# A change to a kernel

A Trainium2 kernel in raw Bass. Each change is traced through the code before it is run; then its result is given, and at the end why.

## The inputs

From the reference program:

~~~python
D_MODEL = 1024
BATCH = 1
SEQ = 256
DEPTH = 1
GDN_HEADS = 8
GDN_DK = 128
GDN_DV = 128
GDN_CONV = 4
GDN_CHUNK = 64
DIL_PATTERN = ((128, 1), (512, 4), (2048, 16))
DIL_HEADS_PER_GROUP = 4
DIL_HD = 128
DIL_BLOCK = 128
N_EXPERTS = 64
TOP_K = 8
N_GROUPS = 8
TOPK_GROUPS = 4
D_EXPERT = 256
D_SHARED = 256
ROUTE_SCALE = 2.5
MOE_TOKEN_BLOCK = 512
EPS = 1e-6
GDN_QK_W = GDN_HEADS * GDN_DK
GDN_V_W = GDN_HEADS * GDN_DV
N_DIL_GROUPS = len(DIL_PATTERN)
DIL_HEADS = N_DIL_GROUPS * DIL_HEADS_PER_GROUP
DIL_W = DIL_HEADS * DIL_HD
DIL_OUT_W = DIL_HEADS_PER_GROUP * DIL_HD
SPLIT_WIDTHS = (GDN_QK_W, GDN_QK_W, GDN_V_W, GDN_V_W, GDN_HEADS, GDN_HEADS,
                DIL_W, DIL_W, DIL_W, D_MODEL, D_MODEL)
IN_W = sum(SPLIT_WIDTHS)
SPLIT_OFFSETS = tuple(sum(SPLIT_WIDTHS[:i + 1]) for i in range(len(SPLIT_WIDTHS) - 1))
DEPTH_2 = 2
N_MIXERS = 2
N_META = 16
N_HEADS = 8
HEAD_DIM = D_MODEL // (2 * N_HEADS)
V_DIM = 2 * HEAD_DIM
CONV_WIDTH = 3
CONV_GROUPS = 8
def setup_inputs(seed=0):
    out = dict(first_inputs(seed))
    for name, value in second_inputs(seed + 1).items():
        if name != "x":
            out[name + "_2"] = value
    return out
def setup_inputs(seed=0):
    import zlib
    import numpy as np
    out = dict(_drawn_inputs(seed))
    spreads = {}
    factors = {'dil_q_norm_g': 3.562, 'dil_k_norm_g': 3.084}
    for name, (base, spread) in spreads.items():
        noise = np.random.default_rng([zlib.crc32(name.encode()), seed]).standard_normal(out[name].shape)
        drawn = base * np.exp(spread * noise) if base else spread * noise
        out[name] = __import__('jax').numpy.asarray(drawn.astype(out[name].dtype))
    for name, factor in factors.items():
        out[name] = (out[name] * factor).astype(out[name].dtype)
    return out
~~~

## The kernel

This version passes the check below. Parts that the changes do not touch are left out, as marked.

~~~python
from contextlib import ExitStack
import concourse.bass as bass
import numpy as np
from concourse import mybir
ALU = mybir.AluOpType
ACT = mybir.ActivationFunctionType
AX = mybir.AxisListType
F32 = mybir.dt.float32
F32R = mybir.dt.float32r
P = 128
D = 1024
KB = 8
T = 256
META = 16
L = T + META
NH = 8
NSLOT = 4
NG = 3
NE = 64
DFF = 4096
EPS = 1e-6
BIG = 1e30
LAM0 = 0.2
RAW = 4
SMALL = [("c", 8), ("b_ada", 48), ("g_mix", 8), ("g_ffn", 8), ("conv", 96), ("gdn_g", 1),
         ("dq_g", 1), ("dk_g", 1), ("norm2", 64), ("conv2", 24), ("subln", 1),
         ("a_log", 8), ("dt", 8), ("rbias", 64)]
LEVELS = [1, 2, 4, 8, 16, 32, 64]
CONST = {"cn": [("ident", 128), ("ones", 128), ("tri", 128), ("eps", 1)],
# ... lines 30 to 32 left out
def columns(table):
    at, out = 0, {}
    for name, n in table:
        out[name] = (at, n)
        at += n
    return out, at
# ... lines 39 to 42 left out
    def low(a, b, s):
        return (a // (2 * s) == b // (2 * s)) & (a // s % 2 == 1) & (b // s % 2 == 0)
    def dil(q, k, g):
        dist = q - k
        ok = (dist >= 0) & ((dist <= 128) if g == 0 else (dist % (4 if g == 1 else 16) == 0))
        return np.where(ok, 0.0, -BIG)
    def away(q0, nk):
        dist = (i + q0) - np.arange(nk)[None, :]
        return np.where(dist >= 0, -dist, -BIG)
# ... lines 52 to 58 left out
class Tok:
    def __init__(self, q, n):
        self.q, self.n, self.used = q, n, False
class Queue:
    def __init__(self, name, sem):
        self.name, self.sem, self.ops = name, sem, []
    def add(self, fn, waits):
        t = Tok(self, len(self.ops))
        for w in waits:
            if w is not None:
                w.used = True
        self.ops.append((fn, [w for w in waits if w is not None], t))
        return t
    def number(self):
        n = 0
        for _, _, t in self.ops:
            if t.used and t.q is self:
                n += 1
            t.value = n
    def emit(self, eng):
        seen = {}
        for fn, waits, t in self.ops:
# ... lines 81 to 92 left out
class DmaLine:
    def __init__(self, sem):
        self.sem, self.count = sem, 0
    def start(self, queue, out, in_, waits):
        self.count += 16
        t = Tok(self, self.count)
        t.value = self.count
        queue.add(lambda e: e.dma_start(out, in_).then_inc(self.sem, 16), waits)
        return t
class Buf:
    def __init__(self, ap):
        self.ap, self._free, self.held = ap, [], False
    def __getitem__(self, k):
        return self.ap[k]
    @property
    def free(self):
        return self._free
    @free.setter
    def free(self, toks):
        self._free, self.held = list(toks), False
class Ring:
    def __init__(self, aps):
        self.bufs, self.n = [Buf(a) for a in aps], 0
    def take(self):
        for _ in self.bufs:
            b = self.bufs[self.n % len(self.bufs)]
            self.n += 1
            if not b.held:
                b.held = True
                return b
        raise AssertionError("every buffer is held")
def stream_plan():
    out = [("w_ada", n) for n in range(8)]
    for p in range(4):
        for j, n in enumerate((p, 4 + p, 8 + p, 12 + p)):
            out += [("w_in", n), ("w_ada", 8 + 4 * p + j)]
    out += [("w_in", n) for n in range(34, 42)]
    out += [("w_in", 16 + n + o) for o in range(2) for n in range(0, 18, 2)]
    out += [("w_up_gdn", n) for n in range(4)] + [("w_up_dil", n) for n in range(2)] + [("w_out", n) for n in range(4)]
    for e in range(NE + 1):
        out += [("w_eg", e), ("w_eu", e)]
        if e:
            out.append(("w_ed", e - 1))
    out.append(("w_ed", NE))
    for p in range(4):
        out += [("w_in2", p), ("w_in2", 4 + p), ("w_in2", 8 + p)]
    for i in range(2):
        out += [("w_out2", 4 * i + n) for n in range(4)]
        out += [("w_up2", 16 * i + n) for n in range(16)] + [("w_down2", 16 * i + n) for n in range(16)]
        if i == 0:
            out += [("w_in2", 12 + 4 * j + p) for p in range(4) for j in range(3)]
    return out
def weave(mains, side, num, den):
    n = 0
    mains = list(mains)
    while mains:
        for g in list(mains):
            if next(g, mains) is mains:
                mains.remove(g)
                continue
            n += num
            while n >= den:
                n -= den
                next(side, None)
def drain(g):
    for _ in g:
        pass
def program(nc, ins, out):
# ... lines 161 to 163 left out
    with ctx:
        def sb(name, cols, dt=F32, scope=ctx):
            return scope.enter_context(nc.sbuf_tensor(name, [P, cols], dt))
        def sbr(name, cols, scope=ctx):
            return sb(name + "_h", cols, F32R, scope)[:, :], sb(name + "_l", cols, F32R, scope)[:, :]
        def sem(name):
            return ctx.enter_context(nc.semaphore(name))
        pe, act, dve, pool, sp = (Queue(n, sem("s_" + n)) for n in ("pe", "act", "dve", "pool", "sp"))
        psum = [ctx.enter_context(nc.psum_tensor(f"ps{i}", [P, 512], F32)) for i in range(8)]
        raw = sb("wraw", RAW * 2048)
        sm_t = sb("sm", nsm)
        cn_t = sb("cn", ncn)
        R = sb("R", KB * L)[:, :].rearrange("p (k t) -> p k t", k=KB)
        HH, HL = (a.rearrange("p (k t) -> p k t", k=KB) for a in sbr("H", KB * L))
        YR = sbr("Y", KB * L)
        wpair = [sbr(f"w{i}", 2048) for i in range(2)]
        def sm(name, a=0, n=None):
            o, w = SM[name]
            return sm_t[:, o + a:o + a + (w - a if n is None else n)]
        def cn(name, a=0, n=None):
            o, w = CN[name]
            return cn_t[:, o + a:o + a + (w - a if n is None else n)]
        ident, ones = cn("ident"), cn("ones")
        def fetch(name, scope, waits):
            table, total = columns(CONST[name])
            t_ = sb("k" + name, total, scope=scope)
            def get(n):
                o, w = table[n]
                return t_[:, o:o + w]
            get.tok = DmaLine(sem("s_" + name)).start(sp, t_[:, :], ins[name], waits)
            return get
        def fetch_all(name, cols, scope, waits):
            t_ = sb("k" + name, cols, scope=scope)[:, :]
            return t_, DmaLine(sem("s_" + name)).start(sp, t_, ins[name], waits)
        misc = [DmaLine(sem(f"s_m{i}")) for i in range(4)]
        t_sm = misc[1].start(act, sm_t[:, :], ins["small"], [])
        t_x = misc[2].start(act, R, ins["x"], [])
        t_cn = misc[0].start(act, cn_t[:, :], ins["cn"], [])
        plan = stream_plan()
        lines = [DmaLine(sem(f"s_w{i}")) for i in range(RAW)]
        raws = [Buf(raw[:, i * 2048:(i + 1) * 2048]) for i in range(RAW)]
        state = {"at": 0, "loaded": 0, "split": 0, "pairs": 0, "used": 0}
        units = {}
        def source(name, n):
            if n == NE and name in ("w_eg", "w_eu", "w_ed"):
                return ins[{"w_eg": "w_sg", "w_eu": "w_su", "w_ed": "w_sd"}[name]]
            return ins[name][n]
        class Unit:
            pass
        def f32(ap):
            return ap.bitcast(F32)
        def weights(*key):
            halve()
            n = state["at"]
            assert plan[n] == key, (plan[n], key)
            state["at"] += 1
            while state["loaded"] < min(len(plan), n + RAW):
                m = state["loaded"]
                b = raws[m % RAW]
                u = units[m] = Unit()
                u.raw, u.k = b, b.ap.rearrange("p (k n) -> p k n", k=KB)
                u.tok = lines[m % RAW].start(sp, b.ap, source(*plan[m]), b.free)
                state["loaded"] += 1
            m = state["split"]
            while m < min(len(plan), n + RAW) and n >= 7:
                if plan[m][0] != "w_ada":
                    if state["pairs"] - state["used"] == 2:
                        break
                    u = units[m]
                    i = state["pairs"] % 2
                    state["pairs"] += 1
                    u.h, u.l = wpair[i]
                    before = pair_free[i]
                    th = copy(act, u.h, u.raw.ap, [u.tok] + before)
                    u.i = i
                    rest.append((u, th, before))
                m += 1
            state["split"] = m
            return units.pop(n)
        pair_free = [[], []]
        rest = []
        def halve():
            while rest:
                u, th, before = rest.pop(0)
                u.split = tt(dve, u.l, u.raw.ap, f32(u.h), ALU.subtract, [th] + before)
                u.raw.free = [u.split]
        def used_up(u, t):
            if hasattr(u, "i"):
                pair_free[u.i] = [t]
                state["used"] += 1
            else:
                u.raw.free = [t]
        def block_of(u, k, c0, n=P, parts=KB):
            w = 2048 // parts
            return u.h[:, k * w + c0:k * w + c0 + n], u.l[:, k * w + c0:k * w + c0 + n]
        def mm(out_ap, pairs, waits, start=True, stop=True, skip=False):
            def f(e):
                n = len(pairs)
                for i, (a, b) in enumerate(pairs):
                    r = e.matmul(out_ap, a, b, start=start and i == 0, stop=stop and i == n - 1,
                                 skip_group_check=skip)
                return r
            return pe.add(f, waits)
        def mm3(out_ap, pairs, waits, start=True, stop=True, skip=False):
            ab = []
            for (ah, al), (bh, bl) in pairs:
                ab += [(ah, bh), (ah, bl), (al, bh)]
            return mm(out_ap, ab, waits, start, stop, skip)
        def two(pair, *idx):
            return pair[0][idx], pair[1][idx]
        def tr(out_ap, in_ap, waits, n=P):
            return pe.add(lambda e: e.transpose(out_ap, in_ap, cn_t[0:n, CN["ident"][0]:CN["ident"][0] + n]), waits)
        def actf(o, i, func, waits, **kw):
            return act.add(lambda e: e.activation(o, i, func, **kw), waits)
        def tt(q, o, a, b, op, waits):
            return q.add(lambda e: e.tensor_tensor(o, a, b, op), waits)
        def ts(q, o, a, s1, s2, op0, op1, waits):
            if s2 is None:
                return q.add(lambda e: e.tensor_scalar(o, a, s1, None, op0), waits)
            return q.add(lambda e: e.tensor_scalar(o, a, s1, s2, op0, op1), waits)
        def stt(o, a, s, b, op0, op1, waits):
            return dve.add(lambda e: e.scalar_tensor_tensor(out=o, in0=a, scalar=s, in1=b, op0=op0, op1=op1), waits)
        def copy(q, o, a, waits):
            if q is act:
                return actf(o, a, ACT.Copy, waits)
            return q.add(lambda e: e.tensor_copy(o, a), waits)
        def recip(o, a, waits):
            return dve.add(lambda e: e.reciprocal(o, a), waits)
        def memset(q, o, v, waits):
            return q.add(lambda e: e.memset(o, v), waits)
        def rmax(o, a, ax, waits):
            return dve.add(lambda e: e.tensor_reduce(o, a, ax, ALU.max), waits)
        banks = Ring([p[:, :] for p in psum])
        eps = cn("eps")
        s1r = Ring([sb(f"st{i}", 512)[:, :] for i in range(4)])
        def rstd(src, n, scale, waits):
            b = s1r.take()
            t1 = actf(b[:, 0:n], src, ACT.Sqrt, list(waits) + b.free + [t_cn], bias=eps, scale=scale)
            t2 = recip(b[:, 0:n], b[:, 0:n], [t1])
            return b, t1, t2
        def split(oh, ol, src, waits, low=pool):
            th = copy(act, oh, src, waits)
            return tt(low, ol, src, f32(oh), ALU.subtract, [th] + list(waits))
        sqr = Ring([sb(f"sq{i}", 512)[:, :] for i in range(3)])
        tfr = Ring([sb(f"tf{i}", 512)[:, :] for i in range(3)])
        class Stats:
            def __init__(self, n):
                self.bk, self.n, self.k = banks.take(), n, 0
            def add(self, a, tok):
                s, n, k = sqr.take(), self.n, self.k
                w = [tok] + s.free
                if k % 3 == 0:
                    t = actf(s[:, 0:n], a, ACT.Square, w)
                else:
                    t = tt(pool if k % 3 == 2 else dve, s[:, 0:n], a, a, ALU.mult, w)
                self.t = mm(self.bk[:, 0:n], [(ones, s[:, 0:n])], [t, t_cn] + self.bk.free, start=k == 0, stop=k == KB - 1)
                s.free = [self.t]
                self.k += 1
            def done(self):
                assert self.k == KB
                rs, ta, tb = rstd(self.bk[:, 0:self.n], self.n, 1.0 / D, [self.t])
                self.bk.free = [ta]
                return rs, tb
        def scaled(x, c0, rs, t_src, gcol, put, t_g=None):
            n = L - c0
            rs, tb = rs
            out_t = []
            for k in range(KB):
                f = tfr.take()
                t = stt(f[:, 0:n], x[:, k, c0:L], gcol(k), rs[:, 0:n], ALU.mult, ALU.mult, [tb, t_g, t_src[k]] + f.free)
                r, f.free = put(k, f[:, 0:n], t)
                out_t.append(r)
            rs.free = [t]
            return out_t
        def to_h(c0, rs, t_src, gcol, shift=None, t_g=None):
            def put(k, f, t):
                h, l = HH[:, k, c0:L], HL[:, k, c0:L]
                if shift is not None:
                    t = ts(dve, f, f, shift(k), None, ALU.add, None, [t])
                th = copy(act, h, f, [t])
                tl = tt(pool, l, f, f32(h), ALU.subtract, [th])
                return tl, [tl]
            return scaled(R, c0, rs, t_src, gcol, put, t_g)
        csl = sb("csl", 8)
        mod = sb("mod", 48)
        s1g = sb("s1g", 8)
        gb = sb("gb", 160)
        lm = sb("lm", 8)
        str_ = Ring([sb(f"sms{i}", 8)[:, :] for i in range(6)])
        t_cs = actf(csl[:, :], sm("c"), ACT.Silu, [t_sm])
        def ada(n, bk, at):
            w = weights("w_ada", n)
            if n < 8:
                ta = ts(dve, w.k[:, 0, :], w.k[:, 0, :], csl[:, 0:1], None, ALU.mult, None, [w.tok, t_cs])
                for k in range(1, 6):
                    ta = stt(w.k[:, k, :], w.k[:, k, :], csl[:, k:k + 1], w.k[:, k - 1, :], ALU.mult, ALU.add, [ta])
                for k in (6, 7):
                    tb = actf(w.k[:, k, :], w.k[:, k, :], ACT.Copy, [w.tok, t_cs], scale=csl[:, k:k + 1])
                for m in range(2):
                    t = mm(bk[:, at + m:at + m + 1], [(w.k[:, k, m * P:(m + 1) * P], ones[:, 0:1]) for k in (6, 7, 5)],
                           [ta, tb, t_cn] + bk.free)
            else:
                for m in range(2):
                    t = mm(bk[:, at + m:at + m + 1], [(w.k[:, k, m * P:(m + 1) * P], csl[:, k:k + 1]) for k in range(KB)],
                           [w.tok, t_cs] + bk.free)
            used_up(w, t)
            if n < 8:
                return t
            t2 = tt(dve, mod[:, 2 * n:2 * n + 2], bk[:, at:at + 2], sm("b_ada", 2 * n, 2), ALU.add, [t, t_sm])
            return t2
        st = Stats(T)
        for k in range(KB):
            st.add(R[:, k, META:L], t_x)
        rs0 = st.done()
        bk = banks.take()
        for n in range(8):
            t_mod1 = ada(n, bk, 2 * n)
        t_mod1 = tt(dve, mod[:, 0:16], bk[:, 0:16], sm("b_ada", 0, 16), ALU.add, [t_mod1, t_sm])
        bk.free = [t_mod1]
        t = ts(dve, s1g[:, :], mod[:, 8:16], 1.0, None, ALU.add, None, [t_mod1])
        t_s1g = tt(dve, s1g[:, :], s1g[:, :], sm("g_mix"), ALU.mult, [t])
        t_h = to_h(META, rs0, [t_x] * KB, lambda k: s1g[:, k:k + 1], shift=lambda k: mod[:, k:k + 1], t_g=t_s1g)
        HX = (HH[:, :, META:L], HL[:, :, META:L])
        def proj(w, m, o, waits, x=HX, tx=None, k0=0, k1=KB):
            for k in range(k0, k1):
                t = mm3(o, [(block_of(w, k, m * P), two(x, slice(None), k, slice(None)))],
                        [w.split, tx[k] if tx else None] + (list(waits) if k == 0 else []), start=k == 0, stop=k == KB - 1)
            return t
        def unit2(key, waits, x=HX, tx=None):
            w = weights(*key)
            bk = banks.take()
            for m in range(2):
                for k in (0, 4):
                    t = proj(w, m, bk[:, m * T:(m + 1) * T], bk.free if m == 0 else [], x=x, tx=tx, k0=k, k1=k + 4)
                    if (m, k) == (0, 4):
                        halve()
                    if (m, k) != (1, 4):
                        yield None
            used_up(w, t)
            yield bk, t
        sd = ExitStack()
        sg = ExitStack()
        qkvz = [Buf(sb(f"qkvz{i}", 2048, scope=sd if i < 2 else sg)[:, :].rearrange("p (b t) -> p b t", b=8)) for i in range(4)]
        GA, GB = qkvz[0].ap, qkvz[1].ap
        cg = fetch("cg", sg, [])
        conv = sm("conv").rearrange("p (b j) -> p b j", b=24)
        def project_pair(p, S):
            B = qkvz[p]
            S["B"] = B.ap
            for j in range(4):
                for r in unit2(("w_in", 4 * j + p), [], tx=t_h):
                    if r is None:
                        yield
                bk, t = r
                ys = B[:, 2 * j:2 * j + 2, :]
                if j == 3:
                    t2 = actf(ys, bk.ap.rearrange("p (m t) -> p m t", m=2), ACT.Silu, [t] + B.free)
                    bk.free = [t2]
                    S["z"] = t2
                else:
                    for m in range(2):
                        b = 8 * j + 2 * p + m
                        x = bk[:, m * T:(m + 1) * T]
                        y = B[:, 2 * j + m, :]
                        tc = ts(dve, y, x, conv[:, b, 3:4], None, ALU.mult, None, [t, t_sm] + B.free)
                        for i in range(1, 4):
                            tc = stt(y[:, i:T], x[:, 0:T - i], conv[:, b, 3 - i:4 - i], y[:, i:T], ALU.mult, ALU.add, [tc])
                    bk.free = [tc]
                    S["qkv"[j]] = actf(ys, ys, ACT.Silu, [tc])
                a = banks.take()
                a.free = [ada(8 + 4 * p + j, a, 0)]
                S["mod"] = a.free[0]
                yield
            for j in range(2):
                ys = B[:, 2 * j:2 * j + 2, :]
                s = sqr.take()
                s2 = s.ap.rearrange("p (m t) -> p m t", m=2)
                t = actf(s2, ys, ACT.Square, [S["qk"[j]]] + s.free)
                bk = banks.take()
                tm = mm(bk[:, :], [(ones, s[:, :])], [t] + bk.free)
                s.free = [tm]
                rs, ta, tb = rstd(bk[:, :], 512, 1.0, [tm])
                bk.free = [ta]
                t = stt(ys, ys, float(P) ** -0.5 if j == 0 else 1.0, rs.ap.rearrange("p (m t) -> p m t", m=2), ALU.mult, ALU.mult, [tb])
                rs.free = [t]
                S["qk"[j]] = t
# ... lines 450 to 457 left out
        YH = tuple(a[:, 0:2048].rearrange("p (h t) -> p h t", h=8) for a in YR)
        t_y = [None] * 8
        def bc4(x):
            return x.unsqueeze(1).to_broadcast([P, 4, P])
        def b4(bank):
            return bank.ap.rearrange("p (m j) -> p m j", m=4)
        def delta(p, S0):
            B = S0["B"]
            def cols(b, i):
                return B[:, b, i * P:(i + 1) * P]
# ... lines 468 to 473 left out
            for n, (m, i) in enumerate(mats):
                t_kk = mm(kk[:, n * P:(n + 1) * P], [(k_(m, i), k_(m, i))], [tk] + kk.free)
            for n, (m, i) in enumerate(mats):
                h = 2 * p + m
# ... lines 478 to 482 left out
            UO, PB, QK = A, X, D2
# ... lines 484 to 556 left out
            A.free = AT.free = M.free = X.free = [t_n, t_m, t_uo]
            def small(dst, lhs, rhs, waits, lfree, q=act):
                bu = banks.take()
                a = mm(bu[:, 0:P], [(lhs, rhs)], list(waits) + bu.free)
                c = copy(q, dst.ap, bu[:, 0:P], [a] + dst.free)
                bu.free = [c]
                for f in lfree:
                    f.free = [a]
                return a, c
# ... lines 566 to 620 left out
        def gate(first, G, tg, war):
            for u in range(4):
                for r in unit2(("w_in", first + u), [], tx=t_h):
                    if r is None:
                        yield
                bk, t = r
                c = actf(G[:, 2 * u:2 * u + 2, :], bk.ap.rearrange("p (m t) -> p m t", m=2), ACT.Sigmoid, [t] + war)
                bk.free = [c]
                tg[u] = c
                yield
# ... lines 631 to 641 left out
        bk = banks.take()
# ... lines 643 to 651 left out
        bk.free = [t2]
# ... lines 653 to 660 left out
        bk = banks.take()
# ... lines 662 to 665 left out
        bk.free = [t10]
# ... lines 667 to 670 left out
        def more_pairs():
            yield from project_pair(2, Ss[2])
            yield from project_pair(3, Ss[3])
        def both_gates():
            yield from gate(34, GA, t_ga, qkvz[0].free)
            yield from gate(38, GB, t_gb_, qkvz[1].free)
# ... lines 677 to 708 left out
        YB = tuple(a.rearrange("p (h t) -> p h t", h=4) for a in sbr("YB", 1024, se))
        sf = ExitStack()
        QD = sb("QD", 6144, scope=sf)[:, :].rearrange("p (b t) -> p b t", b=24)
        VD = sb("VD", 3072, scope=sf)[:, :].rearrange("p (t n) -> p t n", t=2)
# ... lines 713 to 804 left out
        def project_set(o):
            yield from project_dil([o, o + 2, o + 4, o + 6, o + 8, o + 10])
            yield from project_v([o, o + 2, o + 4])
# ... lines 808 to 860 left out
        CT = sb("CT", T, scope=sx)[:, :]
# ... lines 862 to 864 left out
        bk = banks.take()
# ... lines 866 to 871 left out
        bk.free = [t]
# ... lines 873 to 898 left out
        bk = banks.take()
        for i in range(2):
            t = tr(bk[0:64, i * P:(i + 1) * P], cmb[:, i, :], [t_c] + bk.free)
        t_ct = copy(dve, CT[0:64, :], bk[0:64, 0:T], [t])
        bk.free = [t_ct]
        acc = banks.bufs[0:4]
# ... lines 905 to 910 left out
        for b in acc:
            assert not b.held
        def down(e, i, ta):
            w = weights("w_ed", e)
            ah, al = arr[i]
            for j in range(KB):
                bi = j // 2
                t = mm3(acc[bi][:, (j % 2) * T:(j % 2 + 1) * T],
                        [(block_of(w, f, j * P, parts=2), (ah[:, f * T:(f + 1) * T], al[:, f * T:(f + 1) * T])) for f in range(2)],
                        [ta, w.split] + acc[bi].free, start=(e == 0 and j % 2 == 0), stop=(e == NE), skip=True)
            used_up(w, t)
            arr_free[i] = [t]
            return t
        prev = None
        for e in range(NE + 1):
            bg, bu = mb.take(), mb.take()
            w = weights("w_eg", e)
            for f in range(2):
                tg = proj(w, f, bg[:, f * T:(f + 1) * T], bg.free, tx=t_h2)
            used_up(w, tg)
            w = weights("w_eu", e)
            if e < NE:
                bc, cb = mb.take(), cbs.take()
                tcb = mm(bc[:, 0:T], [(cn_t[0:64, CN["ident"][0] + e:CN["ident"][0] + e + 1].to_broadcast([64, P]), CT[0:64, :])],
                         [t_ct] + bc.free)
                tcc = copy(act, cb[:, 0:T], bc[:, 0:T], [tcb] + cb.free)
                bc.free = [tcc]
            for f in range(2):
                tu = proj(w, f, bu[:, f * T:(f + 1) * T], bu.free, tx=t_h2)
            used_up(w, tu)
            a = afr.take()
            t1 = actf(a.ap, bg[:, :], ACT.Silu, [tg] + a.free)
            bg.free = [t1]
            if prev is not None:
                down(*prev)
            a3 = a.ap.rearrange("p (f t) -> p f t", f=2)
# ... lines 947 to 951 left out
            i = e % 2
            t3 = split(arr[i][0], arr[i][1], a.ap, [t2] + arr_free[i])
            a.free = [t3]
            prev = (e, i, t3)
        t_acc = down(*prev)
        for j in range(KB):
            t_r[j] = stt(R[:, j, META:L], acc[j // 2][:, (j % 2) * T:(j % 2 + 1) * T], mod[:, 40 + j:41 + j], R[:, j, META:L],
                         ALU.mult, ALU.add, [t_acc])
            acc[j // 2].free = [t_r[j]]
        st = Stats(L)
        for j in range(KB):
            st.add(R[:, j, :], t_r[j])
# ... lines 964 to 966 left out
        MT = sb("MT", KB * L, scope=s2)[:, :].rearrange("p (b t) -> p b t", b=KB)
        HF = (HH, HL)
        OT = tuple(a.rearrange("p (b t) -> p b t", b=KB) for a in YR)
        QT = [(0, 16), (16, 128), (144, 128)]
        def one(bk):
            return bk[:, 0:L]
        def add_mix(rs, t_src, gi, c0, st=None):
            def put(k, f, t):
                t = tt(pool, R[:, k, c0:L], R[:, k, c0:L], f, ALU.add, [t])
                if st is not None:
                    st.add(R[:, k, c0:L], t)
                return t, [t]
            return scaled(MT, c0, rs, t_src, lambda k: n2[:, gi, k:k + 1], put)
        def mixer_out(layer, tx):
            toks = []
            sm_ = Stats(L)
            for u in range(4):
                w = weights("w_out2", 4 * layer + u)
                for m in range(2):
                    bk = banks.take()
                    t = proj(w, m, one(bk), bk.free, x=OT, tx=tx)
                    c = copy(act if m else dve, MT[:, 2 * u + m, :], one(bk), [t])
                    bk.free = [c]
                    toks.append(c)
                    sm_.add(MT[:, 2 * u + m, :], c)
                used_up(w, t)
            st_ = Stats(L)
            return add_mix(sm_.done(), toks, 4 * layer + 1, 0, st_), st_
        def mlp(layer, tr_, rs, c0):
            th = to_h(0, rs, tr_, lambda k: n2[:, 4 * layer + 2, k:k + 1])
            n = L - c0
            sc_ = ExitStack()
            X2 = tuple(a.rearrange("p (b t) -> p b t", b=32) for a in sbr(f"X{layer}", 32 * L, sc_))
            toks = []
            for u in range(16):
                w = weights("w_up2", 16 * layer + u)
                for m in range(2):
                    bk = banks.take()
                    t = proj(w, m, bk[:, 0:n], bk.free, x=(HH[:, :, c0:L], HL[:, :, c0:L]), tx=th)
                    halve()
                    b = 2 * u + m
                    f = tfr.take()
                    c = actf(f[:, 0:n], bk[:, 0:n], ACT.Relu, [t] + f.free)
                    c2 = tt(dve, f[:, 0:n], f[:, 0:n], bk[:, 0:n], ALU.mult, [c])
                    bk.free = [c2]
                    c3 = split(X2[0][:, b, c0:L], X2[1][:, b, c0:L], f[:, 0:n], [c2])
                    f.free = [c3]
                    toks.append(c3)
                used_up(w, t)
            dt_ = []
            sm_ = Stats(n)
            for g in range(4):
                bks = [banks.take(), banks.take()]
                for kc in range(4):
                    w = weights("w_down2", 16 * layer + 4 * g + kc)
                    for m in range(2):
                        for k in range(KB):
                            t = mm3(bks[m][:, 0:n], [(block_of(w, k, m * P), two(X2, slice(None), 8 * kc + k, slice(c0, L)))],
                                    [w.split, toks[8 * kc + k]] + bks[m].free, start=kc == 0 and k == 0, stop=kc == 3 and k == KB - 1)
                    used_up(w, t)
                for m in range(2):
                    c = copy(act if m else dve, MT[:, 2 * g + m, c0:L], bks[m][:, 0:n], [t])
                    bks[m].free = [c]
                    dt_.append(c)
                    sm_.add(MT[:, 2 * g + m, c0:L], c)
            sc_.close()
            st_ = None if layer else Stats(L)
            return add_mix(sm_.done(), dt_, 4 * layer + 3, c0, st_), st_
        t_hh = to_h(0, st.done(), t_r, lambda k: n2[:, 0, k:k + 1])
        sa = ExitStack()
# ... lines 1037 to 1042 left out
        s.free = [t]
        t = actf(lm[:, 0:2], lm[:, 0:2], ACT.Exp, [t])
        t = tt(dve, lm[:, 2:3], lm[:, 0:1], lm[:, 1:2], ALU.subtract, [t])
        t_lam = ts(dve, lm[:, 2:3], lm[:, 2:3], LAM0, None, ALU.add, None, [t])
        t_sub = ts(dve, lm[:, 3:4], sm("subln"), 1.0 - LAM0, None, ALU.mult, None, [t_sm])
        QK2 = sb("QK2", 16 * L, scope=sa)[:, :].rearrange("p (b t) -> p b t", b=16)
        VV = sb("VV", 3072, scope=sa)[:, :].rearrange("p (t n) -> p t n", t=3)
        ps_ = Ring([sb(f"pp{i}", 544, scope=sa)[:, :].rearrange("p (c k) -> p c k", c=2) for i in range(3)])
        at_ = Ring([sb(f"at{i}", 384, scope=sa)[:, :].rearrange("p (j q) -> p j q", j=3) for i in range(2)])
        t_over = t_acc
        t_vz = memset(pool, VV[:, 0, :], 0.0, [t_over, t_r[7]])
# ... lines 1054 to 1061 left out
        def project_heads(p):
            for j in range(2):
                w = weights("w_in2", 4 * j + p)
                for m in range(2):
                    bk = banks.take()
                    for k in (0, 4):
                        t = proj(w, m, one(bk), bk.free, x=HF, tx=t_hh, k0=k, k1=k + 4)
                        if k == 0:
                            yield
                    b = 8 * j + 2 * p + m
                    c = actf(QK2[:, b, :], one(bk), ACT.Copy, [t, t_over, t3], scale=1.0 if j else 0.125)
                    bk.free = [c]
                    tqk[b] = c
                    if m == 1:
                        used_up(w, t)
                    yield
            w = weights("w_in2", 8 + p)
            for i, (q0, nq) in enumerate(QT):
                bk = banks.take()
                for k in range(KB):
                    t = mm3(bk[:, 0:256], [(two(HF, slice(None), k, slice(q0, q0 + P)), block_of(w, k, 0, 256))],
                            [w.split, t_hh[k]] + bk.free, start=k == 0, stop=k == KB - 1)
                c = copy(dve, VV[0:nq, i, p * 256:(p + 1) * 256], bk[0:nq, 0:256], [t, t_vz])
                bk.free = [c]
                if i == 2:
                    used_up(w, t)
                yield
            t_vv[p] = c
        def attend(h):
            p = h // 2
            if True:
                slope = 2.0 ** (-(h + 1))
                ob = banks.take()
                for i, (q0, nq) in enumerate(QT):
                    nk = q0 + nq
                    bc = [banks.take(), banks.take()]
                    for c in range(2):
                        t = mm(bc[c][0:nq, 0:nk], [(QK2[64 * c:64 * c + 64, h, q0:q0 + nq], QK2[64 * c:64 * c + 64, 8 + h, 0:nk])],
                               [tqk[h], tqk[8 + h]] + bc[c].free)
                    pb = ps_.take()
                    for c in range(2):
                        tb = stt(pb[0:nq, c, 0:nk], c2(f"nd{i}")[0:nq, :], slope, bc[c][0:nq, 0:nk], ALU.mult, ALU.add, [t, c2.tok] + pb.free)
                        bc[c].free = [tb]
                    sv = str_.take()
                    t = rmax(sv[0:nq, 0:2], pb[0:nq, :, 0:nk], AX.X, [tb] + sv.free)
                    t = ts(dve, sv[0:nq, 2:4], sv[0:nq, 0:2], -1.0, None, ALU.mult, None, [t])
                    for c in range(2):
                        te = actf(pb[0:nq, c, 0:nk], pb[0:nq, c, 0:nk], ACT.Exp, [t], bias=sv[0:nq, 2 + c:3 + c],
                                  accum_out=sv[0:nq, 4 + c:5 + c])
                    t = recip(sv[0:nq, 6:8], sv[0:nq, 4:6], [te])
                    t = ts(dve, sv[0:nq, 7:8], sv[0:nq, 7:8], lm[0:nq, 2:3], None, ALU.mult, None, [t, t_lam])
                    t1 = ts(dve, pb[0:nq, 1, 0:nk], pb[0:nq, 1, 0:nk], sv[0:nq, 7:8], None, ALU.mult, None, [t])
                    t1 = stt(pb[0:nq, 0, 0:nk], pb[0:nq, 0, 0:nk], sv[0:nq, 6:7], pb[0:nq, 1, 0:nk], ALU.mult, ALU.subtract, [t1])
                    sv.free = [t1]
                    yield
                    bt = banks.take()
                    for j in range(i + 1):
                        k0, n_ = QT[j]
                        tx = tr(bt[0:n_, j * P:j * P + nq], pb[0:nq, 0, k0:k0 + n_], [t1] + bt.free, n=nq)
                    at = at_.take()
                    c1 = copy(act, at[0:16, 0, 0:nq], bt[0:16, 0:nq], [tx] + at.free)
                    if i:
                        c1 = copy(act, at[:, 1:i + 1, 0:nq], bt[:, P:(i + 1) * P].rearrange("p (j q) -> p j q", j=i), [tx])
                    bt.free = [c1]
                    pb.free = [tx]
                    yield
                    t = mm(ob[:, q0:q0 + nq], [(VV[:, j, h * P:(h + 1) * P], at[:, j, 0:nq]) for j in range(i + 1)],
                           [c1, t_vv[p]] + ob.free)
                    at.free = [t]
                f = tfr.take()
                c = copy(act, f[:, 0:L], one(ob), [t] + f.free)
                ob.free = [c]
                s = sqr.take()
                d = tt(pool, s[:, 0:L], f[:, 0:L], f[:, 0:L], ALU.mult, [c] + s.free)
                yield
                bs = banks.take()
                e = mm(bs[:, 0:L], [(ones, s[:, 0:L])], [d] + bs.free)
                s.free = [e]
                rs, f1, f2 = rstd(bs[:, 0:L], L, 1.0 / P, [e])
                bs.free = [f1]
                t = stt(f[:, 0:L], f[:, 0:L], lm[:, 3:4], rs[:, 0:L], ALU.mult, ALU.mult, [f2, c, t_sub])
                rs.free = [t]
                t_ot[h] = split(OT[0][:, h, :], OT[1][:, h, :], f[:, 0:L], [t])
                f.free = [t_ot[h]]
                yield
        drain(project_heads(0))
        for p in range(4):
            side = project_heads(p + 1) if p < 3 else iter(())
            weave([attend(2 * p), attend(2 * p + 1)], side, 2, 3)
            drain(side)
        tr_, st = mixer_out(0, t_ot)
        sa.close()
        tr_, st = mlp(0, tr_, st.done(), 0)
        t_hh = to_h(0, st.done(), tr_, lambda k: n2[:, 4, k:k + 1])
        sa = ExitStack()
        BCU = sb("BCU", 24 * L, scope=sa)[:, :].rearrange("p (b t) -> p b t", b=24)
        yv = Ring([sb(f"yv{i}", L, scope=sa)[:, :] for i in range(2)])
        cv = sm("conv2").rearrange("p (b j) -> p b j", b=8)
        t_ot = [None] * KB
        for p in range(4):
            tb_ = {}
            for j in range(3):
                w = weights("w_in2", 12 + 4 * j + p)
                for m in range(2):
                    bk = banks.take()
                    t = proj(w, m, one(bk), bk.free, x=HF, tx=t_hh)
                    c = copy(act, BCU[:, 8 * j + 2 * p + m, :], one(bk), [t, tr_[7]])
                    bk.free = [c]
                    tb_[j, m] = c
                used_up(w, t)
            for m in range(2):
                k = 2 * p + m
                u_ = BCU[:, 16 + k, :]
                y_ = yv.take()
                t = tt(pool, u_, u_, BCU[:, 8 + k, :], ALU.mult, [tb_[1, m], tb_[2, m]])
                t = ts(dve, y_.ap, u_, cv[:, k, 2:3], None, ALU.mult, None, [t] + y_.free)
                for j in (1, 2):
                    t = stt(y_[:, j:L], u_[:, 0:L - j], cv[:, k, 2 - j:3 - j], y_[:, j:L], ALU.mult, ALU.add, [t])
                t = tt(pool, y_.ap, y_.ap, BCU[:, k, :], ALU.mult, [t, tb_[0, m]])
                t_ot[k] = split(OT[0][:, k, :], OT[1][:, k, :], y_.ap, [t])
                y_.free = [t_ot[k]]
        tr_, st = mixer_out(1, t_ot)
# ... lines 1184 to 1186 left out
        s2.close()
        for q in (pe, act, dve, pool, sp):
            q.number()
        block = ctx.enter_context(nc.Block())
        @block.tensor
        def _(e):
            pe.emit(e)
        @block.scalar
        def _(e):
            act.emit(e)
        @block.vector
        def _(e):
            dve.emit(e)
        @block.gpsimd
        def _(e):
            pool.emit(e)
        @block.sync
        def _(e):
            sp.emit(e)
            e.wait_ge(t_out.q.sem, t_out.value)
def tile_weights(w, cols=256):
    K, N = w.shape
    return np.ascontiguousarray(w.reshape(K // P, P, N // cols, cols).transpose(2, 1, 0, 3)).reshape(N // cols, P, -1)
def by_feature(v):
    v = np.asarray(v)
    return v.reshape(-1, P).T
def kernel(**inputs):
# ... lines 1214 to 1217 left out
    q3, z, ba, rest = wi[:, :3072], wi[:, 3072:4096], wi[:, 4096:4112], wi[:, 4112:]
# ... lines 1219 to 1242 left out
        "w_ada": tile_weights(a["w_ada"][0]),
# ... lines 1244 to 1260 left out
    ins = {k[3:]: nc.dram_tensor(k, v.shape, F32, kind="ExternalInput").ap() for k, v in arrays.items()}
    out = nc.dram_tensor("out_0", (P, KB, T), F32, kind="ExternalOutput").ap()
# ... lines 1263 to 1267 left out
~~~

## The check

Each version is built for the chip and then run in the instruction-level simulator with its race detector on. The run must end, and the outputs must be finite and agree with the reference within bounds. A version can fail by a data race, a semaphore race, a deadlock, NaN or inf, wrong values, a read of memory that it has not written, or a refusal by the build. The simulator fills memory that was never written with NaN and refuses most reads of bytes that still belong to an earlier tile. The race detector takes semaphore waits and drains, with what follows from them, as order. Queue order serves between TensorE's matmuls and transposes, except in the row-tile case below; on another engine it does not order a compute instruction's write after an earlier compute instruction's read, whatever the distance. It also counts as data races, when nothing orders them, two engines on one PSUM bank and 32-partition quadrant, reads included; two matmuls from different row tiles of one tiling mode into one bank and quadrant; and two Pool instructions in which different Q7 cores both read or both write the same 16 partitions, the cores being counted from each operand's start partition. A wait on an engine's compute instruction covers its earlier compute instructions. Most reads of SBUF or PSUM bytes last written under another tensor's name are refused, padding included.

## Change 1, to the kernel above

~~~diff
--- before.py
+++ after.py
@@ -202,7 +202,7 @@
         plan = stream_plan()
         lines = [DmaLine(sem(f"s_w{i}")) for i in range(RAW)]
         raws = [Buf(raw[:, i * 2048:(i + 1) * 2048]) for i in range(RAW)]
-        state = {"at": 0, "loaded": 0, "split": 0, "pairs": 0, "used": 0}
+        state = {"at": 0, "loaded": 0, "split": 0, "pairs": 0}
         units = {}
         def source(name, n):
             if n == NE and name in ("w_eg", "w_eu", "w_ed"):
@@ -213,7 +213,6 @@
         def f32(ap):
             return ap.bitcast(F32)
         def weights(*key):
-            halve()
             n = state["at"]
             assert plan[n] == key, (plan[n], key)
             state["at"] += 1
@@ -223,34 +222,45 @@
                 u = units[m] = Unit()
                 u.raw, u.k = b, b.ap.rearrange("p (k n) -> p k n", k=KB)
                 u.tok = lines[m % RAW].start(sp, b.ap, source(*plan[m]), b.free)
+                u.part = [None, None]
                 state["loaded"] += 1
-            m = state["split"]
-            while m < min(len(plan), n + RAW) and n >= 7:
-                if plan[m][0] != "w_ada":
-                    if state["pairs"] - state["used"] == 2:
-                        break
-                    u = units[m]
+            if n >= 7:
+                split_next()
+            return units.pop(n)
+        pair_free = [[[], []], [[], []]]
+        def split_next():
+            while state["split"] < state["loaded"]:
+                if plan[state["split"]][0] != "w_ada":
+                    u = units[state["split"]]
                     i = state["pairs"] % 2
+                    free = pair_free[i]
+                    u.i, (u.h, u.l) = i, wpair[i]
+                    a, b, c = (x.rearrange("p (k m n) -> p m k n", k=KB, m=2) for x in (u.h, u.l, u.raw.ap))
+                    todo = [m for m in range(2) if u.part[m] is None and free[m] is not None]
+                    if len(todo) == 2:
+                        th = copy(act, u.h, u.raw.ap, [u.tok] + free[0] + free[1])
+                        u.part = [tt(dve, u.l, u.raw.ap, f32(u.h), ALU.subtract, [th] + free[0] + free[1])] * 2
+                    else:
+                        for m in todo:
+                            th = copy(act, a[:, m], c[:, m], [u.tok] + free[m])
+                            u.part[m] = tt(dve, b[:, m], c[:, m], f32(a[:, m]), ALU.subtract, [th] + free[m])
+                    for m in todo:
+                        free[m] = None
+                    if None in u.part:
+                        return
+                    u.split = u.part[1]
+                    u.raw.free = [u.split]
                     state["pairs"] += 1
-                    u.h, u.l = wpair[i]
-                    before = pair_free[i]
-                    th = copy(act, u.h, u.raw.ap, [u.tok] + before)
-                    u.i = i
-                    rest.append((u, th, before))
-                m += 1
-            state["split"] = m
-            return units.pop(n)
-        pair_free = [[], []]
-        rest = []
-        def halve():
-            while rest:
-                u, th, before = rest.pop(0)
-                u.split = tt(dve, u.l, u.raw.ap, f32(u.h), ALU.subtract, [th] + before)
-                u.raw.free = [u.split]
+                state["split"] += 1
+        def half_used(u, t):
+            pair_free[u.i][0] = [t]
+            split_next()
+        def used(m, u, t):
+            half_used(u, t) if m == 0 else used_up(u, t)
         def used_up(u, t):
             if hasattr(u, "i"):
-                pair_free[u.i] = [t]
-                state["used"] += 1
+                pair_free[u.i] = [[t], [t]] if pair_free[u.i][0] is None else [pair_free[u.i][0], [t]]
+                split_next()
             else:
                 u.raw.free = [t]
         def block_of(u, k, c0, n=P, parts=KB):
@@ -387,7 +397,7 @@
         def proj(w, m, o, waits, x=HX, tx=None, k0=0, k1=KB):
             for k in range(k0, k1):
                 t = mm3(o, [(block_of(w, k, m * P), two(x, slice(None), k, slice(None)))],
-                        [w.split, tx[k] if tx else None] + (list(waits) if k == 0 else []), start=k == 0, stop=k == KB - 1)
+                        [w.part[m], tx[k] if tx else None] + (list(waits) if k == 0 else []), start=k == 0, stop=k == KB - 1)
             return t
         def unit2(key, waits, x=HX, tx=None):
             w = weights(*key)
@@ -396,7 +406,7 @@
                 for k in (0, 4):
                     t = proj(w, m, bk[:, m * T:(m + 1) * T], bk.free if m == 0 else [], x=x, tx=tx, k0=k, k1=k + 4)
                     if (m, k) == (0, 4):
-                        halve()
+                        half_used(w, t)
                     if (m, k) != (1, 4):
                         yield None
             used_up(w, t)
@@ -415,6 +425,9 @@
                     if r is None:
                         yield
                 bk, t = r
+                a = banks.take()
+                a.free = [ada(8 + 4 * p + j, a, 0)]
+                S["mod"] = a.free[0]
                 ys = B[:, 2 * j:2 * j + 2, :]
                 if j == 3:
                     t2 = actf(ys, bk.ap.rearrange("p (m t) -> p m t", m=2), ACT.Silu, [t] + B.free)
@@ -430,9 +443,6 @@
                             tc = stt(y[:, i:T], x[:, 0:T - i], conv[:, b, 3 - i:4 - i], y[:, i:T], ALU.mult, ALU.add, [tc])
                     bk.free = [tc]
                     S["qkv"[j]] = actf(ys, ys, ACT.Silu, [tc])
-                a = banks.take()
-                a.free = [ada(8 + 4 * p + j, a, 0)]
-                S["mod"] = a.free[0]
                 yield
             for j in range(2):
                 ys = B[:, 2 * j:2 * j + 2, :]
@@ -985,11 +995,11 @@
                 for m in range(2):
                     bk = banks.take()
                     t = proj(w, m, one(bk), bk.free, x=OT, tx=tx)
+                    used(m, w, t)
                     c = copy(act if m else dve, MT[:, 2 * u + m, :], one(bk), [t])
                     bk.free = [c]
                     toks.append(c)
                     sm_.add(MT[:, 2 * u + m, :], c)
-                used_up(w, t)
             st_ = Stats(L)
             return add_mix(sm_.done(), toks, 4 * layer + 1, 0, st_), st_
         def mlp(layer, tr_, rs, c0):
@@ -1003,7 +1013,7 @@
                 for m in range(2):
                     bk = banks.take()
                     t = proj(w, m, bk[:, 0:n], bk.free, x=(HH[:, :, c0:L], HL[:, :, c0:L]), tx=th)
-                    halve()
+                    used(m, w, t)
                     b = 2 * u + m
                     f = tfr.take()
                     c = actf(f[:, 0:n], bk[:, 0:n], ACT.Relu, [t] + f.free)
@@ -1012,7 +1022,6 @@
                     c3 = split(X2[0][:, b, c0:L], X2[1][:, b, c0:L], f[:, 0:n], [c2])
                     f.free = [c3]
                     toks.append(c3)
-                used_up(w, t)
             dt_ = []
             sm_ = Stats(n)
             for g in range(4):
@@ -1068,12 +1077,11 @@
                         t = proj(w, m, one(bk), bk.free, x=HF, tx=t_hh, k0=k, k1=k + 4)
                         if k == 0:
                             yield
+                    used(m, w, t)
                     b = 8 * j + 2 * p + m
                     c = actf(QK2[:, b, :], one(bk), ACT.Copy, [t, t_over, t3], scale=1.0 if j else 0.125)
                     bk.free = [c]
                     tqk[b] = c
-                    if m == 1:
-                        used_up(w, t)
                     yield
             w = weights("w_in2", 8 + p)
             for i, (q0, nq) in enumerate(QT):
@@ -1081,10 +1089,10 @@
                 for k in range(KB):
                     t = mm3(bk[:, 0:256], [(two(HF, slice(None), k, slice(q0, q0 + P)), block_of(w, k, 0, 256))],
                             [w.split, t_hh[k]] + bk.free, start=k == 0, stop=k == KB - 1)
+                if i == 2:
+                    used_up(w, t)
                 c = copy(dve, VV[0:nq, i, p * 256:(p + 1) * 256], bk[0:nq, 0:256], [t, t_vz])
                 bk.free = [c]
-                if i == 2:
-                    used_up(w, t)
                 yield
             t_vv[p] = c
         def attend(h):
@@ -1165,10 +1173,10 @@
                 for m in range(2):
                     bk = banks.take()
                     t = proj(w, m, one(bk), bk.free, x=HF, tx=t_hh)
+                    used(m, w, t)
                     c = copy(act, BCU[:, 8 * j + 2 * p + m, :], one(bk), [t, tr_[7]])
                     bk.free = [c]
                     tb_[j, m] = c
-                used_up(w, t)
             for m in range(2):
                 k = 2 * p + m
                 u_ = BCU[:, 16 + k, :]
~~~

### Trace

1. The hunks in order.
- `state` loses `"used"`.
- `weights` loses its opening `halve()` and the old split loop. Each unit gains `u.part = [None, None]`, and `split_next()` is called for n >= 7.
- `pair_free` becomes two halves for each of the two `wpair` buffers. `split_next`, `half_used` and `used` are new, and `used_up` is rewritten.
- `proj` waits on `w.part[m]` instead of `w.split`.
- `unit2` calls `half_used(w, t)` after (0, 4).
- `project_pair` runs `ada(8 + 4 * p + j, ...)` before the convolution.
- `mixer_out`, `mlp`, `project_heads` and the last mixer call `used(m, w, t)` per half, and the V part calls `used_up` before its copy.
No buffer grows. SBUF `wraw`, `w0` and `w1`, the bank taken by `ada`, and token waits are touched.

2. Are the new views legal? `"p (k m n) -> p m k n"` with k=8, m=2, n=128 covers 2048 columns. `a[:, m]` is [128, 8, 128] with row step 256, on SBUF, read and written by ScalarE and VectorE. Partitions come from dim 0. `block_of(w, k, m * P)` reads columns k*256+m*128, exactly half m. Nothing is illegal here.

3. Does a consumer that waits on one half miss the other? The `w_down2` and V code wait on `w.split = u.part[1]`. If part 1 is made after part 0 on VectorE, a wait on part 1 covers part 0's earlier VectorE instruction, and each of those waited for its own ScalarE copy. `u.raw.free = [u.split]` covers the reads of raw in the same way.

4. The first trips. At n=7, `loaded` becomes 11. Units 0 to 7 are `w_ada` and are skipped. Unit 8 (`w_in` 0) gets pair 0 whole, 9 is skipped, and unit 10 gets pair 1 whole; both pairs are [None, None].
At n=8 unit 11 is loaded and skipped, so `split` = `loaded` = 12. `half_used(8)` sets `pair_free[0][0] = [t]` and `split_next` finds nothing. `used_up(8)` sees non-None and stores [[t0], [t1]].
At n=9 unit 12 is loaded into raw slot 0, waiting on unit 8's split, and takes pair 0 whole with both tokens. The alternating `w_in`/`w_ada` stretch is sound.

5. The moved `ada` call: `plan` has the `w_ada` entry right after each `w_in`, so the assertion holds. `ada` takes its own bank; `bk` remains held until its free list is set. `a.free` holds the VectorE add that reads the bank. The convolution waits on `t` from `unit2`, and that `t` is not overwritten. This closes.

6. Middle trip, where matmul units become consecutive. Plan indices 8 to 39 are the four pairs of `w_in`/`w_ada`. Index 36 is `w_in` 11 (pair 0), 38 is `w_in` 15 (pair 1), 39 is `w_ada` 23, and 40 to 47 are `w_in` 34 to 41.
At n=37, unit 40 is loaded. Unit 36 is used, so 40 takes pair 0 whole and pair 0 is [None, None].
At n=38, `loaded` = 42, so unit 41 is present. Its pair is 1, still held by 38 with [None, None], so `todo` is empty and the function returns.

7. `half_used(38)` sets `pair_free[1][0] = [t]`. `split_next` now has `todo = [0]` for unit 41, writes half 0 of `wpair[1]`, and sets `free[0] = None`. Question: what does `used_up(38)` do with that None?

8. The line is `pair_free[u.i] = [[t], [t]] if pair_free[u.i][0] is None else ...`. The None now means that unit 41 owns half 0, but the branch treats it as a unit with no half release, and stores [[t38], [t38]]. `split_next` then forms `todo = [1]` for unit 41, since `u.part[0]` is set. It splits half 1 and sets only `free[1] = None`. Pair 1 ends as [[t38], None]: half 0 is marked free while it holds unit 41's unread weights. `pairs` then points to pair 0, and `split` = 42 = `loaded`.

9. Does a later line close this before half 0 is taken again? At n=39 unit 42 is loaded. Its pair 0 is held whole by unit 40, so `todo` is empty. At n=40 unit 43 is loaded (`loaded` = 44), and `split_next` stops at 42 again.
`unit2` for 40 runs. `half_used(40)` splits 42's half 0, and `used_up(40)` splits its half 1 and moves `pairs` on. The `while` continues in the same call with unit 43 in pair 1, where `free = [[t38], None]`, so `todo = [0]`.
The ScalarE copy of 43's half 0 into `wpair[1]` is issued, waiting on `[u.tok] + [t38]`; the VectorE subtract into the low half waits on that copy and t38.

10. Unit 41 (`w_in` 35) has not been reached: its matmuls are added only when `gate` makes its next `unit2` call. They wait on `w.part[0]` of unit 41, the earlier split. Unit 43's copy has no wait on any of them. Its `u.tok` is a load into raw slot 3, which waits on the release by `w_ada` 39, earlier on PE than 41's matmuls.
The preceding ScalarE copies of unit 42 wait at most on 40's last matmul. So ScalarE's and VectorE's writes to half 0 of `wpair[1]` are unordered with TensorE's reads for unit 41. The Trainium skill says engines are independent streams synchronized only through semaphores, so queue positions on different engines give no order.

11. Could a deadlock or build stop come earlier? Unit 41's matmuls do not wait on 43, and 43's copy waits only on past work, so there is no cycle. `units[state["split"]]` holds unit 43, not yet popped, and 43's half 1 is completed at `used_up(41)`, before `weights` asks for it. No assertion is hit. The left-out `project_dil` and `up_gdn` lines are not needed for this result.

12. The remaining places. The same stale half recurs wherever consecutive units use `used` or `unit2`, as in `mixer_out`, `mlp`, `project_heads` and the last mixer. Expert units call `used_up` without a half release, so there [[t], [t]] is right when the pair is [None, None].

13. Weighing: the overwrite of unit 41's half 0 is fixed by recorded order and tokens, hence present on every run, in the gate stretch. Wrong weights could follow and give finite wrong values, but the missing order between the ScalarE write and the TensorE reads is met first. The forecast is a data race on `wpair[1]`.

Verdict before the run: it fails with a data race (chance of passing: 4 in 100).

### Result

The version failed with a data race.

~~~text
RaceCondition: Single-core race (core 0)
WRITE(w1_h) without proper synchronization with prior op READ(w1_h) which is PE instruction #1428, but this WRITE is only synchronized with PE instructions through #1422.
Prior Instruction I-1624 :  PE Matmult out=[dt.float32@ps3_set:[[512, 128], [1, 256]]] in=[dt.float32r@H_l_set+16:[[2176, 128], [1, 256]], dt.float32r@w1_h_set:[[2048, 128], [1, 128]]] start_tensor_calc=False stop_tensor_calc=False tile_size=(128, 128) tile_position=(0, 0) 
Current Instruction I-19200 : ACT Activation wait:S[s_w3]>=176 out=[dt.float32r@w1_h_set:[[2048, 128], [256, 8], [1, 128]]] in=[dt.float32@wraw_set+6144:[[8192, 128], [256, 8], [1, 128]], 0, 1, 0] func=ActivationFunctionType.Copy  update:S[s_act]++1
~~~

## Trying a fix

Steps 8 to 10 found this. The current line's `s_w3` >= 176 is 11 loads of 16, the eleventh being unit 43; its half-0 copy writes `w1_h`. Prior PE read #1428 is unit 41's, while the wait reaches only #1422. `used_up` must remember the early release.

~~~diff
--- before.py
+++ after.py
@@ -223,5 +223,5 @@
                 u.raw, u.k = b, b.ap.rearrange("p (k n) -> p k n", k=KB)
                 u.tok = lines[m % RAW].start(sp, b.ap, source(*plan[m]), b.free)
-                u.part = [None, None]
+                u.part, u.early = [None, None], False
                 state["loaded"] += 1
             if n >= 7:
@@ -254,4 +254,5 @@
                 state["split"] += 1
         def half_used(u, t):
+            u.early = True
             pair_free[u.i][0] = [t]
             split_next()
@@ -260,5 +261,7 @@
         def used_up(u, t):
             if hasattr(u, "i"):
-                pair_free[u.i] = [[t], [t]] if pair_free[u.i][0] is None else [pair_free[u.i][0], [t]]
+                if not u.early:
+                    pair_free[u.i][0] = [t]
+                pair_free[u.i][1] = [t]
                 split_next()
             else:
~~~

After `half_used`, `used_up` frees only half 1, so unit 43 can take half 0 only after unit 41 releases it. Units without an early release still free both halves. Every unit keeps both parts before `weights` returns it, and each wait names an operation already recorded, so no cycle forms. No buffer or bank changes. The remaining risk is a later fault that the race hid, or left-out code with its own release. Chance of passing: 88 in 100.

The patched version passed the check.

The run confirms that a release remembered per unit removes the race in this check, though the patched version was not run on a chip. It cures the fault. The copy of unit 43's half 0 now waits for unit 41's own release, an order the buffer needs, and no part of the change is given up. `used_up` is shared by all callers, so the same lines serve `mixer_out`, `mlp` and `project_heads`, none of which was tested alone.

## Why change 1 failed

The deciding rule is the code's own token bookkeeping, with the Trainium skill's overview page, by which engines synchronize only through semaphores: a half may be marked free only by the unit that holds it. In the first kernel `state["pairs"] - state["used"] == 2` and one token for each whole pair protected these lines. A chip would be exposed to the same overwrite of unread weights; its effect was not run.

The trace in hindsight. The forecast was right. Step 8 decided it: the None left by the new owner is read as no half release. Steps 9 and 10 hold as well, and the failing run settles them: no later line closes the stale half, and the order is missing. Step 12's further sites (`mixer_out`, `mlp`, `project_heads`) are not named by the message; in the patched version `u.early` covers them through the shared `used_up`. Step 11 set aside the left-out lines, and the result did not rest on them.

To carry over. When a buffer's release is split into halves, check whether the final release can mistake a half already handed to a new owner for one never released. Trace the first two adjacent users of the same buffer pair, where the half is taken between the two releases.
